# A change to a kernel

A Trainium2 kernel in raw Bass. Each change is traced through the code before it is run; then its result is given, and at the end why.

## The inputs

From the reference program:

~~~python
D_MODEL = 1024
BATCH = 1
SEQ = 256
DEPTH = 1
FOURIER_GROUPS = 4
FOURIER_GROUP_DIM = 128
D_FOURIER = FOURIER_GROUPS * FOURIER_GROUP_DIM
D_CONV = D_MODEL
CONV_WIDTH = 3
N_BRANCHES = 2
D_IN_PROJ = D_FOURIER + 3 * D_CONV + N_BRANCHES * D_MODEL
N_EXPERTS = 16
EC_CAPACITY = 2
D_EXPERT = 2048
N_MOD = 6
RMS_EPS = 1e-6
PLE_DIM = 256
EPS = 1e-6
LRU_WIDTH = 1024
LRU_BLOCKS = 8
LRU_BLOCK = LRU_WIDTH // LRU_BLOCKS
LRU_CONV = 4
LRU_C = 8.0
N_HEADS = 8
HEAD_DIM = 128
N_KV_HEADS = 2
GROUP = N_HEADS // N_KV_HEADS
ATTN_WIDTH = N_HEADS * HEAD_DIM
KV_WIDTH = N_KV_HEADS * HEAD_DIM
IDX_HEADS = 8
IDX_DIM = 64
TOPK_MAX = 256
Q_BLOCK = 128
N_BUCKETS = 32
MAX_DISTANCE = 128
D_FF = 3072
FFN_CONV = 3
IN_SPLITS = (LRU_WIDTH, LRU_WIDTH, ATTN_WIDTH, KV_WIDTH, KV_WIDTH,
             IDX_HEADS * IDX_DIM, IDX_DIM, IDX_HEADS, D_MODEL, D_MODEL)
IN_WIDTH = sum(IN_SPLITS)
DEPTH_3 = 2
N_MIXERS = 3
HEAD_DIM_3 = 64
N_HEADS_3 = D_MODEL // HEAD_DIM_3
D_FF_3 = 2816
def setup_inputs(seed=0):
    out = dict(first_inputs(seed))
    for name, value in second_inputs(seed + 1).items():
        if name != "x":
            out[name + "_2"] = value
    for name, value in third_inputs(seed + 2).items():
        if name != "x":
            out[name + "_3"] = value
    return out
def setup_inputs(seed=0):
    import zlib
    import numpy as np
    out = dict(_drawn_inputs(seed))
    spreads = {}
    factors = {'g_norm_mix': 3.415,
     'b_gate': 7.129,
     'g_norm_moe': 4.852,
     'b_router': 8.0,
     'lru_conv_b_2': 3.728,
     'lru_ba_2': 8.0,
     'lru_bx_2': 8.0,
     'q_norm_2': 7.429,
     'k_norm_2': 7.9,
     'ffn_conv_b_2': 8.0,
     'ple_norm_2': 6.779,
     'ffn1_norm_3': 8.0,
     'mix_norm_3': 8.0,
     'ffn2_norm_3': 8.0,
     'nsa_ck_pe_3': 8.0,
     'swa_sinks_3': 166.33,
     'final_norm_3': 186.408,
     'nsa_cv_pe_3': 8.0}
    for name, (base, spread) in spreads.items():
        noise = np.random.default_rng([zlib.crc32(name.encode()), seed]).standard_normal(out[name].shape)
        drawn = base * np.exp(spread * noise) if base else spread * noise
        out[name] = jnp.asarray(drawn.astype(out[name].dtype))
    for name, factor in factors.items():
        out[name] = (out[name] * factor).astype(out[name].dtype)
    return out
~~~

## The kernel

This version passes the check below. Parts that the changes do not touch are left out, as marked.

~~~python
from contextlib import ExitStack
import numpy as np
import concourse.bass as bass
from concourse import mybir
T, D = 256, 1024
P = 128
TT, DC = T // P, D // P
EPS = 1e-6
NEG = -1e30
NE, CAP, DE = 16, 32, 2048
F2, F3 = 3072, 2816
NSLOT, SLAB = 3, 4096
NCELL = 16
NB, BL, BS = 15, 32, 16
# ... lines 15 to 58 left out
    at, where, cols = 0, {}, []
# ... lines 60 to 80 left out
    at, where, rows = 0, {}, []
# ... lines 82 to 87 left out
class Plan:
# ... lines 89 to 95 left out
    def add(self, name, kinds, frees=(), times=1, split=0):
        self.split0[name], self.split_body[name] = self.splits, split
        self.splits += split * times
        for k in range(times):
            self.split_end += [self.batches + k * len(kinds) + f + 1 for f in frees[:split]]
        self.batch0[name], self.work0[name], self.slab0[name] = self.batches, self.works, self.slabs
        self.kinds[name], self.times[name] = kinds, times
        self.slab0_body[name] = len(frees)
        for k in range(times):
            self.slab_end += [self.batches + k * len(kinds) + f + 1 for f in frees]
        self.batches += times * len(kinds)
        self.works += times * kinds.count("W")
        self.slabs += times * len(frees)
    def done(self, name, i):
# ... lines 110 to 119 stand in the diff
        p.add(f"mod{m}a", "W", [0])
        p.add(f"mod{m}b", "W")
    p.add("norm0", "WWWW")
    p.add("uf", "WW", [1], split=1)
    p.add("dft_a", "WWWW")
    p.add("dft_b", "WW")
    for s in range(10):
        p.add(f"in{s}", "WW", [1], split=1)
# ... lines 128 to 134 left out
    p.add("norm1a", "WW")
# ... lines 136 to 138 left out
    p.add("norm1b", "WW")
    p.add("router", "WW")
# ... lines 141 to 169 left out
    p.add("w_out2", "AA", [0, 1])
# ... lines 171 to 175 left out
    p.add("ple", "WW" * 2 + "WWWW", [1, 3, 7], split=2)
    for n in range(4):
# ... lines 178 to 181 left out
        if n == 0:
            p.add("nsa_norm", "WWWW")
            p.add("nsa_kv0", "WW", [1], split=1)
            p.add("nsa_kv12", "WW" * 2, [1, 3], split=2)
            p.add("nsa_g", "W")
            p.add("nsa_rope_k", "W" * 3)
            p.add("nsa_q", "WWWW", [1, 3], split=2)
            p.add("nsa_rope", "W" * 4)
# ... lines 190 to 196 stand in the diff
            p.add("swa_kv", "W", [0], split=1)
# ... lines 198 to 204 stand in the diff
    fp32, fp32r, bf16 = mybir.dt.float32, mybir.dt.float32r, mybir.dt.bfloat16
    ALU = mybir.AluOpType
    ACT = mybir.ActivationFunctionType
    AX = mybir.AxisListType
    plan = make_plan()
    ctx = ExitStack()
    def sb(name, shape):
        return ctx.enter_context(nc.sbuf_tensor(name, shape, fp32))
    twins = {}
    def twinned(name, shape):
        with nc.sbuf_tensor(name, shape, fp32) as plain:
            pass
        twins[name] = ctx.enter_context(nc.sbuf_tensor(f"{name}_r", shape, fp32r))
        return plain
    def sem(name):
        return ctx.enter_context(nc.semaphore(name))
    n_const = sum(w for _, w in const_at.values())
    n_col = sum(w for _, w in col_at.values())
    n_row = sum(w for _, w in row_at.values())
# ... lines 224 to 231 left out
    A = [twinned(f"A{i}", [P, 2048]) for i in range(9) if i not in (1, 2)]
# ... lines 233 to 244 left out
    ident16 = ctx.enter_context(nc.sbuf_tensor("ident16", [P, P], bf16))
    masks16 = ctx.enter_context(nc.sbuf_tensor("masks16", [P, 2 * TT, T], bf16))
    causal16, window16 = masks16[:, 0:TT, :], masks16[:, TT:2 * TT, :]
# ... lines 248 to 251 left out
    def const(name, shape=None, **k):
        at, n = const_at[name]
        v = consts[:, at:at + n]
        return v.rearrange(shape, **k) if shape else v
    def col(name, i=0, n=1):
        return cols[:, col_at[name][0] + i:col_at[name][0] + i + n]
    def row(name):
        at, n = row_at[name]
        return rows[:, at:at + n]
    small_at = [0]
    def narrow(n):
        small_at[0] += n
        assert small_at[0] <= 640
        return small[:, small_at[0] - n:small_at[0]]
# ... lines 266 to 331 left out
    o_high, o_low = twins["hT"], fm(twins["A8"])
# ... lines 333 to 339 left out
    def split_areas(name, s):
# ... lines 341 to 354 left out
        if name.startswith("ffn3") and name.endswith("_end") and s >= 3:
# ... lines 356 to 372 left out
    p_gate = A[6][:, :].rearrange("p (h t n) -> p h t n", h=2, t=TT)
    q3 = fm(A[0])
# ... lines 375 to 381 stand in the diff
          A[5][:, 960:1920].rearrange("p (m g b) -> p m g b", m=16, g=4)]
    hid_c = [A[2][:, 1024:1084], A[2][:, 1084:1144]]
    kc = A[2][:, 1144:1264].rearrange("p (d g b) -> p d g b", d=2, g=4)
    vc = A[2][0:NB, 1264:1520]
    gate3 = narrow(96).rearrange("p (t b h) -> p t b h", t=TT, b=3)
    pc = A[6][:, 0:480].rearrange("p (t h b) -> p t h b", t=TT, h=16)
    cm, cr = (narrow(32).rearrange("p (t h) -> p t h", t=TT) for _ in range(2))
# ... lines 389 to 403 stand in the diff
    slab_loaded = [sem(f"slab_loaded{i}") for i in range(NSLOT)]
    cell_loaded = [sem(f"cell_loaded{i}") for i in range(NCELL)]
# ... lines 406 to 410 left out
    def filled(eng, name, i, it=0):
        eng.wait_ge(products_done, plan.done(name, i) + it * len(plan.kinds[name]))
# ... lines 413 to 419 left out
    def work_bank(name, i):
        return bank[4 + plan.work(name, i) % 4]
    def copied(eng, name, i, it=0):
        w = plan.work(name, i)
        eng.wait_ge(bank_copied[w % 4], w // 4 + 1 + it * (plan.kinds[name].count("W") // 4))
    def frees(ins, name, i):
        return ins.then_inc(bank_copied[plan.work(name, i) % 4], 1)
# ... lines 427 to 433 left out
    def wide(a, dim, n):
        shape = list(a.shape)
        assert shape[dim] == 1
        shape[dim] = n
        return a.broadcast_to(shape)
# ... lines 439 to 447 left out
    S = {n: sem(n) for n in names}
# ... lines 449 to 466 left out
    def cell_ready(eng, i, pair):
        eng.wait_ge(cell_loaded[i % NCELL], 48 * pair + 16 * (i // NCELL + 1))
# ... lines 469 to 472 left out
    def _(sp):
# ... lines 474 to 488 left out
        def gate_up(slot, w, f0, width):
            dst = ring[slot][:, :].rearrange("p (k n) -> p k n", k=8)
            gate = w[:, bass.ds(f0, 256)].rearrange("(k p) n -> p k n", p=P)
# ... lines 492 to 567 left out
        with sp.Fori(1, NE // 2 - 1) as pair:
            for i in range(48):
                sp.wait_ge(products_done, cell_used(i, pair))
# ... lines 571 to 607 left out
        def ffn3(n, w_gu, w_down):
            ffn_group(f"ffn3_{n}_first", w_gu, w_down, F3, 0)
            loop(f"ffn3_{n}", ffn_slab(f"ffn3_{n}", w_gu, w_down, F3, 512))
            end = f"ffn3_{n}_end"
            for s in range(3):
                load(end, s, gate_up(slot(end, s), w_gu, F3 - 768 + 256 * s, F3))
            load(end, 3, row_block(slot(end, 3), w_down, F3 - 768, 4))
            load(end, 4, row_block(slot(end, 4), w_down, F3 - 256, 2))
# ... lines 616 to 637 left out
    def _(pe):
        mm = nc.tensor.matmul
        def open_bank(name, i, it=0):
            w = plan.work(name, i)
            if w >= 4:
                pe.wait_ge(bank_copied[w % 4], w // 4 + it * (plan.kinds[name].count("W") // 4))
            return bank[4 + w % 4]
# ... lines 645 to 658 left out
        def h_parts(k, at=0, n=T):
            return h_high[:, k, at:at + n], h_low[:, k, at:at + n]
        def batch(ins):
            ins.then_inc(products_done, 1)
# ... lines 663 to 823 left out
        late = [open_bank("norm1b", g) for g in range(2)]
# ... lines 825 to 1121 left out
        def ffn3(n, k):
            raw_normT(k, f"ffnorm{n}")
            tiles = hidden_tiles(n)
            name = f"ffn3_{n}"
            ffn_first(name + "_first", k, tiles)
            ffn_loop(name, tiles + 4)
            ffn_end(name + "_end", tiles + 4 + 4 * plan.times[name], 6)
# ... lines 1129 to 1167 left out
        for d in range(2):
            last = mm(b[64 * d:64 * d + 64, 0:60], ck_w2[:, :], hid_c[0], start=True, stop=True,
                      tile_position=(0, 64 * d), skip_group_check=True)
        batch(last)
        b = open_bank("cmp_kv", 1)
        for g in range(4):
            last = mm(b[0:NB, g * 64:(g + 1) * 64], hid_c[1][:, g * NB:(g + 1) * NB], cv_w2[:, :],
# ... lines 1175 to 1178 left out
        for t in range(TT):
            b = open_bank("cmp_s", t)
            for m in range(8):
# ... lines 1182 to 1234 stand in the diff
        ffn3(2, 9)
        raw_normT(10, "swa_norm")
# ... lines 1237 to 1247 left out
        rope("swa_rope_k", 0, k4)
        for s in range(2):
            feature_major3("swa_q", 2 * s, s, h_parts)
        all_copied("swa_q", range(4))
        for i in range(4):
# ... lines 1253 to 1282 stand in the diff
    @block.scalar
    def _(act):
        run = nc.scalar.activation
        def copy_out(name, i, dst, n=512, scale=1.0, rows_=P, it=0):
            filled(act, name, i, it)
            frees(run(dst, work_bank(name, i)[0:rows_, 0:n], ACT.Copy, scale=scale), name, i)
        def squares(k):
            for t in range(TT):
                run(junk[:, t, :], x[:, t, :], ACT.Square, accum_out=ss[:, t:t + 1]).then_inc(S["squares_done"], 1)
        def part_squares(k, h):
            for t in range(TT):
                p = TT * h + t
                act.wait_ge(S["x_new"], x_parts(k, p + 1))
                run(acc[t][h][:, :], x[:, t, 512 * h:512 * h + 512], ACT.Square, scale=D ** -0.5,
                    accum_out=ss4[:, p:p + 1]).then_inc(S["squares_done"], 1)
        def raw_norm(k, name, gain):
            part_squares(k, 0)
            for g in range(4):
                filled(act, name, g)
                for c in range(2):
                    i = 2 * g + c
                    ins = run(h_high[:, i, :], work_bank(name, g)[:, c * T:(c + 1) * T], ACT.Identity,
                              scale=gain[:, i:i + 1])
                ins.then_inc(S["high_norm"], 1)
            part_squares(k, 1)
        def copy_rstd_row(k):
            n = R_NORMS.index(k)
            act.wait_ge(S["r_summed"], n + 1)
            run(r_row[:, :], bank[0][:, 0:T], ACT.Copy).then_inc(S["r_row_ready"], 1)
        def high(name, s, it=0):
# ... lines 1313 to 1316 left out
            for at, area in halves(name, s):
                run(area[:, :], w[:, at:at + area.shape[1]], ACT.Copy).then_inc(S["high_ready"], 1)
        def two(name, i, fn):
# ... lines 1320 to 1336 left out
        for g in range(4):
            filled(act, "norm0", g)
            for c in range(2):
                k = 2 * g + c
                for dst in (hT[:, k, :], h_high[:, k, :]):
                    ins = run(dst, work_bank("norm0", g)[:, c * T:(c + 1) * T], ACT.Identity,
                              scale=g_mix[:, k:k + 1], bias=modc[:, k:k + 1])
# ... lines 1344 to 1349 left out
        for i in range(2):
            filled(act, "dft_b", i)
            run(y_high[:, 2 * i:2 * i + 2, :].rearrange("p g t -> p (g t)"), work_bank("dft_b", i)[:, :],
                ACT.Copy).then_inc(S["y_high"], 1)
        for s in range(10):
# ... lines 1355 to 1360 left out
            for half in range(2):
# ... lines 1362 to 1365 left out
                if s >= 6:
                    i = 2 * (s - 6) + half
                    dst = (f_ga, f_gb)[i // 4]
                    two(f"in{s}", half, lambda f, b: run(dst[:, 2 * (i % 4) + f, :], b, ACT.Sigmoid,
                                                         bias=col("b_gate", 2 * i + f)))
# ... lines 1371 to 1380 left out
        for t in range(TT):
            act.wait_ge(S["x_new"], x_parts(1, 3 + t))
            run(acc[t][1][:, :], x[:, t, 512:D], ACT.Square, scale=D ** -0.5,
                accum_out=ss4[:, 2 + t:3 + t]).then_inc(S["squares_done"], 1)
# ... lines 1385 to 1391 left out
        run(logit[:, :, :], logit[:, :, :], ACT.Exp).then_inc(S["exp_ready"], 1)
# ... lines 1393 to 1402 left out
        run(sp_a, sp_a, ACT.Exp).then_inc(S["lam_exp_out"], 1)
# ... lines 1404 to 1408 left out
        for h in range(2):
            for t in range(TT):
# ... lines 1411 to 1413 left out
                for dst, src, total in ((acc[t][h][:, :], acc[t][h][:, :], ss4),
                                        (junk[:, t, part], x[:, t, part], sg4)):
                    run(dst, src, ACT.Square, scale=D ** -0.5,
                        accum_out=total[:, p:p + 1]).then_inc(S["squares_done"], 1)
# ... lines 1418 to 1443 left out
        run(l_t[:, :, :], l_t[:, :, :], ACT.Sqrt, scale=2.0).then_inc(S["mult_out"], 1)
# ... lines 1445 to 1478 left out
        for t in range(TT):
            act.wait_ge(S["att_in"], t + 1)
            for h in range(8):
                ins = run(att[t][:, h, :], att[t][:, h, :], ACT.Exp, bias=nm2[:, t, h:h + 1],
                          accum_out=rs2[:, t, h:h + 1])
# ... lines 1484 to 1491 left out
        def gate(b, fn, n):
# ... lines 1493 to 1523 left out
        for i in range(4):
            filled(act, "ple", i)
            frees(run(p_gate[:, i // 2, i % 2, :], work_bank("ple", i)[:, :], ACT.Sigmoid,
                      scale=rstd[:, i % 2:i % 2 + 1]), "ple", i)
        def ffn3(n, k, before, i):
            filled(act, before, i)
            name = f"ffn3_{n}"
            high(name + "_first", 0)
            raw_norm(k, f"ffnorm{n}", col("ffn1_norm_3" if n % 2 == 0 else "ffn2_norm_3", 8 * (n // 2), 8))
            tiles = hidden_tiles(n)
            ffn_first(name + "_first", name, k, ACT.Silu, tiles)
            ffn_loop(name, ACT.Silu, tiles + 4)
            ffn_end(name + "_end", 6, ACT.Silu, tiles + 4 + 4 * plan.times[name])
# ... lines 1537 to 1541 left out
        copy_out("nsa_kv0", 0, kraw[:, 0:2, :].rearrange("p g t -> p (g t)"))
        copy_out("nsa_kv0", 1, vraw[:, :, :].rearrange("p g t -> p (g t)"))
        copy_rstd_row(7)
        high("nsa_kv12", 1)
        for b in range(2):
            if b:
                high("nsa_q", 0)
            copy_out("nsa_kv12", 2 * b, kraw[:, 2 + 2 * b:4 + 2 * b, :].rearrange("p g t -> p (g t)"))
            filled(act, "nsa_kv12", 2 * b + 1)
            for t in range(TT):
                ins = run(v3[:, b, t, :], work_bank("nsa_kv12", 2 * b + 1)[:, t * T:(t + 1) * T], ACT.Identity,
                          scale=rstd[:, t:t + 1])
            frees(ins, "nsa_kv12", 2 * b + 1)
        filled(act, "nsa_g", 0)
        for t in range(TT):
            ins = run(gate3[:, t, :, :].rearrange("p b h -> p (b h)"), work_bank("nsa_g", 0)[:, 48 * t:48 * t + 48],
                      ACT.Sigmoid, scale=rstd[:, t:t + 1])
# ... lines 1559 to 1565 stand in the diff
        filled(act, "cmp_kv", 0)
        act.wait_ge(S["zeroed"], 2)
        for d in range(2):
            half = slice(64 * d, 64 * d + 64)
            ins = run(kc[half, d, :, :].rearrange("p g b -> p (g b)"), work_bank("cmp_kv", 0)[half, 0:60], ACT.Copy)
        frees(ins, "cmp_kv", 0)
# ... lines 1572 to 1598 stand in the diff
        raw_norm(10, "swa_norm", col("mix_norm_3", 8, 8))
        high("swa_q", 0)
        filled(act, "swa_kv", 0)
        run(k4, work_bank("swa_kv", 0)[:, 0:T], ACT.Copy)
        act.wait_ge(S["rstd_ready"], norm_no(10))
        for t in range(TT):
            ins = run(v4[:, t, :], work_bank("swa_kv", 0)[:, T + t * P:T + (t + 1) * P], ACT.Identity,
                      scale=rstd[:, t:t + 1])
        frees(ins, "swa_kv", 0)
# ... lines 1608 to 1633 stand in the diff
    def _(pool):
        pool.dma_start(cols[:, :], dram("cols")).then_inc(cols_loaded, 16)
# ... lines 1636 to 1640 left out
        first = [(x[:, :, :], dram("x").rearrange("(t p) d -> p t d", p=P)), (consts[:, :], dram("consts"))]
        assert 16 * len(first) == N_FIRST
        loaded(pool, "mod0a", 0)
        for dst, src in first:
# ... lines 1645 to 1653 left out
        loads = [(rows[:, :], wide(dram("rows"), 0, P)), (masks_in, dram("masks")),
# ... lines 1655 to 1674 left out
        pool.dma_start(row("gate_m"), wide(dram("final_norm"), 0, P)).then_inc(S["final_row_in"], 16)
# ... lines 1676 to 1678 left out
    def _(dve):
        v = nc.vector
        link = Chain(dve, "dve")
# ... lines 1682 to 1694 left out
        def low(name, s, it=0):
            slot = (plan.slab0[name] + s) % NSLOT
            for half, (at, area) in enumerate(halves(name, s)):
                dve.wait_ge(S["high_ready"], 2 * split_number(name, s, it) - 1 + half)
                part = slice(at, at + area.shape[1])
# ... lines 1700 to 1785 left out
        for half in range(2):
# ... lines 1787 to 1867 left out
        v.tensor_tensor(logit[:, :, :], logit[:, :, :], wide(rmax[:, :].rearrange("p (t a) -> p t a", a=1), 2, NE),
                        ALU.subtract).then_inc(S["logit_ready"], 1)
# ... lines 1870 to 1938 left out
        for half in range(2):
# ... lines 1940 to 2026 left out
        for i in range(5):
# ... lines 2028 to 2031 left out
            v.reciprocal(r[:, :], r[:, :]).then_inc(S["msq_ready"], 1)
# ... lines 2033 to 2061 left out
        for t in range(TT):
# ... lines 2063 to 2072 left out
            v.tensor_reduce(nm2[:, t, :], att[t][:, :, :], AX.X, ALU.max, negate=True).then_inc(S["att_in"], 1)
        for t in range(TT):
            for i in (2 * t, 2 * t + 1):
                copied(dve, "gate_a", i)
                filled(dve, "lru_out", i)
                two = slice(2 * i, 2 * i + 2)
# ... lines 2079 to 2085 left out
        for i in range(4):
            copied(dve, "gate_b", i)
            filled(dve, "attn_out", i)
            two = slice(2 * i, 2 * i + 2)
# ... lines 2090 to 2176 left out
        def ffn3(n, k, following=None):
            name = f"ffn3_{n}"
            low_norm(k, f"ffnorm{n}", col("ffn1_norm_3" if n % 2 == 0 else "ffn2_norm_3", 8 * (n // 2), 8))
            rstd_diag(k)
            tiles = hidden_tiles(n)
            ffn_first(name + "_first", name, k, gate_tile, tiles)
            ffn_loop(name, gate_tile, tiles + 4)
            ffn_end(name + "_end", 6, gate_tile, tiles + 4 + 4 * plan.times[name])
            if following:
                low(following, 0)
            add_parts(k + 1, name + "_end", (7, 8), rstd_half)
        def rope_tables(k):
            rstd_row_in(k)
            v.tensor_tensor(cos_r[:, :], const("rope_cos"), r_row[:, :], ALU.mult)
            v.tensor_tensor(sin_r[:, :], const("rope_sin"), r_row[:, :], ALU.mult).then_inc(S["rope_table"], 1)
            dve.wait_ge(S["rope_table"], 1 + (k == 10))
        def rope(name, i, a, n):
            filled(dve, name, i)
            sin, cos = (a_[:, :].rearrange("p (a t) -> p a t", a=1) for a_ in (sin_r, cos_r))
            if n > 1:
                sin, cos = wide(sin, 1, n), wide(cos, 1, n)
            t_ = tmp[i % 2][:, 0:n * T].rearrange("p (c t) -> p c t", c=n)
            frees(v.tensor_tensor(t_, work_bank(name, i)[:, 0:n * T].rearrange("p (c t) -> p c t", c=n), sin,
                                  ALU.mult), name, i)
# ... lines 2201 to 2218 stand in the diff
        low("nsa_kv12", 0)
        low("nsa_kv12", 1)
        rope_tables(7)
        low("nsa_q", 0)
# ... lines 2223 to 2225 left out
        low("nsa_q", 1)
        dve.wait_ge(S["rope_ready"], 3)
        v.memset(kc[:, :, :, :], 0.0).then_inc(S["zeroed"], 1)
        for half in range(2):
            part = slice(64 * half, 64 * half + 64)
            v.tensor_copy(kp[0:64, half:4:2, :], kraw[part, 0:2, :])
            v.tensor_copy(kp[64:128, half:4:2, 0:T - 1], kraw[part, 0:2, 1:T])
            r_part = r_row[part, :].rearrange("p (a t) -> p a t", a=1)
            v.tensor_tensor(vp[0:64, half:4:2, :], vraw[part, :, :], wide(r_part, 1, 2), ALU.mult)
            ins = v.tensor_tensor(vp[64:128, half:4:2, 0:T - 1], vraw[part, :, 1:T],
                                  wide(r_part[:, :, 1:T], 1, 2), ALU.mult)
        link(ins)
        for i, (src, pe_) in enumerate(((kp, "nsa_ck_pe_3"), (vp, "nsa_cv_pe_3"))):
            for a in range(2):
                win = src[:, :, BS * a:BS * a + BS * NB].rearrange("p g (b m two) -> p m g b two", b=NB, two=2)
                bias = wide(wide(col(pe_, 8 * a, 8).rearrange("p (m a b) -> p m a b", a=1, b=1), 2, 4), 3, NB)
                for m in range(8):
                    ins = v.tensor_tensor(xb[i][:, 8 * a + m, :, :], win[:, m, :, :, 0], bias[:, m, :, :], ALU.add)
# ... lines 2244 to 2253 stand in the diff
            copied(dve, "nsa_q", i)
            rope("nsa_rope", i, q3[:, 2 * i:2 * i + 2, :], 2)
# ... lines 2256 to 2276 stand in the diff
        link(v.tensor_tensor(cr[:, :, :], cr[:, :, :], gate3[:, :, 0, :], ALU.mult))
        link(v.tensor_tensor(pc[:, :, :, :].rearrange("p t h b -> p (t h) b"), pc[:, :, :, :].rearrange("p t h b -> p (t h) b"),
                             wide(cr[:, :, :].rearrange("p t (h a) -> p (t h) a", a=1), 2, NB), ALU.mult))
        for t in range(TT):
            ins = v.tensor_tensor(pc[:, t, :, :], pc[:, t, :, :],
                                  wide(const("cmp_one", "p (t a b) -> p t a b", t=TT, a=1)[:, t, :, :], 1, 16),
                                  ALU.mult)
        ins.then_inc(S["cmp_ready"], 1)
        def attention_low(name, i, n, m):
            dve.wait_ge(S["o_high"], n)
# ... lines 2287 to 2302 stand in the diff
        ffn3(1, 8, "ffn3_2_first")
        ffn3(2, 9, "swa_kv")
        low_norm(10, "swa_norm", col("mix_norm_3", 8, 8))
        rstd_diag(10)
        low("swa_q", 0)
        low("swa_q", 1)
# ... lines 2309 to 2311 left out
        frees(v.tensor_tensor(tmp[0][:, 0:T], work_bank("swa_rope_k", 0)[:, 0:T], sin_r[:, :], ALU.mult),
              "swa_rope_k", 0)
# ... lines 2314 to 2353 stand in the diff
        ffn3(3, 11)
        dve.wait_ge(S["x_new"], x_parts(12, 4))
        mean(12)
        dve.wait_ge(S["final_row_in"], 16)
        for t in range(TT):
            v.scalar_tensor_tensor(xn[:, t, :], x[:, t, :], rstd[:, t:t + 1], row("gate_m"), ALU.mult, ALU.mult)\
                .then_inc(S["out_ready"], 1)
    ctx.close()
# ... lines 2362 to 2390 left out
~~~

## The check

Each version is built for the chip and then run in the instruction-level simulator with its race detector on. The run must end, and the outputs must be finite and agree with the reference within bounds. A version can fail by a data race, a semaphore race, a deadlock, NaN or inf, wrong values, a read of memory that it has not written, or a refusal by the build. The simulator fills memory that was never written with NaN and refuses most reads of bytes that still belong to an earlier tile.

## Change 1, to the kernel above

~~~diff
--- before.py
+++ after.py
@@ -110,10 +110,17 @@
         return self.batch0[name] + i + 1
     def work(self, name, i):
         return self.work0[name] + self.kinds[name][:i].count("W")
-def pair_scores(m, n_s, n_w):
-    return 0 if m == 0 else n_s + (n_s + n_w) * (m - 1)
-def pair_rest(m, n_s, n_w):
-    return n_s + (n_s + n_w) * m + (n_s if m < 7 else 0)
+def nsa_at(m, part, i=0):
+    if part == "scores":
+        return i if m == 0 else nsa_at(m - 1, "first") + 3 * i
+    first = 2 + 8 * m
+    if part == "turned":
+        return first + (1 + i + i // 2 if m < 7 else i)
+    return first + {"first": 0, "cmp": 6, "out": 7}[part] - (2 if m == 7 else 0)
+def swa_at(m, part, i=0):
+    if part == "scores":
+        return 0 if m == 0 else 4 * m - 3
+    return 4 * m + 1 + (1 if m < 7 else 0) + (i if part == "turned" else 2)
 def make_plan():
     p = Plan()
     for m in range(4):
@@ -190,7 +197,7 @@
             p.add("cmp_hid", "WW", [1])
             p.add("cmp_kv", "WW")
             p.add("cmp_s", "WW")
-            p.add("nsa_heads", "AAAA" + ("AAAA" + "WWWWWW") * 7 + "WWWWWW")
+            p.add("nsa_heads", "AA" + ("AWWAWW" + "WW") * 7 + "WWWWWW")
             p.add("nsa_out", "AA", [0, 1], split=2)
         if n == 2:
             p.add("swa_norm", "WWWW")
@@ -198,7 +205,7 @@
             p.add("swa_rope_k", "W")
             p.add("swa_q", "WWWW", [1, 3], split=2)
             p.add("swa_rope", "W" * 4)
-            p.add("swa_heads", "AA" + ("AA" + "WWW") * 7 + "WWW")
+            p.add("swa_heads", "A" + ("A" + "WWW") * 7 + "WWW")
             p.add("swa_out", "AA", [0, 1], split=2)
     return p
 def network(nc, dram, out, const_at, col_at, row_at):
@@ -375,7 +382,7 @@
     kraw = A[1][:, 0:1536].rearrange("p (c t) -> p c t", t=T)
     vraw = A[1][:, 1536:2048].rearrange("p (c t) -> p c t", t=T)
     v3 = A[2][:, 0:1024].rearrange("p (b t n) -> p b t n", b=2, t=TT)
-    kd = [A[i][:, :].rearrange("p (g d t) -> p g d t", g=4, d=2) for i in (3, 4)]
+    kk = [A[3][:, at:at + 1024].rearrange("p (g t) -> p g t", g=4) for at in (0, 1024)]
     kp = A[4][:, 0:1024].rearrange("p (g t) -> p g t", g=4)
     vp = A[4][:, 1024:2048].rearrange("p (g t) -> p g t", g=4)
     xb = [A[5][:, 0:960].rearrange("p (m g b) -> p m g b", m=16, g=4),
@@ -389,15 +396,20 @@
     p3 = [A[a][:, 512 * i:512 * i + 512].rearrange("p (d s) -> p d s", d=2) for a in (7, 1) for i in range(4)]
     pT3 = [AB[:, 512 * i:512 * i + 384] for i in range(4)]
     pcT = AB[0:NB, 2048:2560]
-    nm3 = [narrow(2) for _ in range(8)]
-    rs3 = [narrow(2) for _ in range(8)]
-    rw3 = [narrow(2) for _ in range(8)]
+    nm3, rs3, rw3 = (narrow(16).rearrange("p (m b t d) -> p m b t d", m=2, b=2, t=2) for _ in range(3))
     v4 = A[2][:, 0:256].rearrange("p (t n) -> p t n", t=TT)
     k4 = A[1][:, 0:256]
-    kd4 = A[3][:, 0:1024].rearrange("p (g d t) -> p g d t", g=2, d=2)
-    sk = [narrow(2) for _ in range(4)]
+    kk4 = A[3][:, 0:512].rearrange("p (g t) -> p g t", g=2)
+    sk = narrow(8).rearrange("p (m t d) -> p m t d", m=2, t=2)
+    sink_neg = narrow(16)
+    def seen(t):
+        return P * (t + 1)
+    def scores_of(pair, t):
+        return bank_pair[pair][:, :].rearrange("p (d n) -> p d n", d=2)[:, :, P * t:P * t + seen(t)]
     skew = nc.dram_tensor("bias_rows", [P * 8 * 512], fp32, kind="Internal").ap()
-    bank = [ctx.enter_context(nc.psum_tensor(f"bank{i}", [P, 512], fp32)) for i in range(8)]
+    bank_pair = [ctx.enter_context(nc.psum_tensor(f"bank_pair{i}", [P, 1024], fp32)) for i in range(2)]
+    bank = [pair[:, at:at + 512] for pair in bank_pair for at in (0, 512)]
+    bank += [ctx.enter_context(nc.psum_tensor(f"bank{i}", [P, 512], fp32)) for i in range(4, 8)]
     acc = [[bank[0], bank[1]], [bank[2], bank[3]]]
     products_done = sem("products_done")
     bank_copied = [sem(f"bank_copied{i}") for i in range(4)]
@@ -1182,53 +1194,60 @@
                 last = mm(b[:, 2 * m * NB:(2 * m + 2) * NB], q3[:, m, t * P:(t + 1) * P], kc[:, :, m // 2, :],
                           start=True, stop=True)
             batch(last)
-        def masked_scores(b, m, t, keys, neg):
-            both = b[:, :].rearrange("p (d s) -> p d s", d=2)
-            mm(both, q3[:, m, t * P:(t + 1) * P], keys, start=True, stop=False)
-            batch(mm(both, ident16[:, :], wide(neg[:, t:t + 1, :], 1, 2), start=False, stop=True))
-        def nsa_scores(m):
-            for br in range(2):
-                for t in range(TT):
-                    s = 2 * br + t
-                    if m:
-                        pe.wait_ge(S["exp3_done"], 4 * (m - 1) + s + 1)
-                    masked_scores(bank[s], m, t, kd[br][:, m // 2, :, :], causal16)
+        def head_scores(pair, m, keys):
+            for t in range(TT):
+                for d in range(2):
+                    half = slice(64 * d, 64 * d + 64)
+                    last = mm(bank[2 * pair + d][:, P * t:P * t + seen(t)], q3[half, m, t * P:(t + 1) * P],
+                              keys[half, 0:seen(t)], start=False, stop=True, tile_position=(64 * d, 0),
+                              skip_group_check=True)
+            batch(last)
+        def nsa_scores(m, br):
+            if m:
+                pe.wait_ge(S["exp3_done"], 2 * (m - 1) + br + 1)
+            for d in range(2):
+                mm(bank[2 * br + d][:, :].rearrange("p (a n) -> p a n", a=2)[:, :, 0:P], ident16[:, :],
+                   wide(causal16[:, 0:1, 0:P], 1, 2), start=True, stop=False, skip_group_check=True)
+            head_scores(br, m, kk[br][:, m // 2, :])
         pe.wait_ge(S["masks16_ready"], 2)
-        nsa_scores(0)
+        for br in range(2):
+            nsa_scores(0, br)
         for m in range(8):
             g = m // 2
-            n = pair_rest(m, 4, 6)
-            if m < 7:
-                nsa_scores(m + 1)
             for br in range(2):
-                pe.wait_ge(S["p3_ready"], 4 * m + 2 * br + 2)
+                if m < 7:
+                    nsa_scores(m + 1, br)
+                pe.wait_ge(S["p3_ready"], 2 * m + br + 1)
                 for d in range(2):
-                    b = open_bank("nsa_heads", n + 2 * br + d)
+                    b = open_bank("nsa_heads", nsa_at(m, "turned", 2 * br + d))
                     batch(causal_blocks(b, lambda t: p3[4 * (m % 2) + 2 * br + t][:, d, :]))
             if m == 0:
                 pe.wait_ge(S["cmp_ready"], 1)
-            b = open_bank("nsa_heads", n + 4)
+            b = open_bank("nsa_heads", nsa_at(m, "cmp"))
             for d in range(2):
                 for t in range(TT):
                     last = nc.tensor.transpose(b[0:NB, d * T + t * P:d * T + (t + 1) * P], pc[:, t, 2 * m + d, :],
                                                ident)
             batch(last)
-            b = open_bank("nsa_heads", n + 5)
-            for i in range(5):
-                copied(pe, "nsa_heads", n + i)
+            b = open_bank("nsa_heads", nsa_at(m, "out"))
+            copied(pe, "nsa_heads", nsa_at(m, "cmp"))
+            side = [dict(tile_position=(0, 64 * d), skip_group_check=True) for d in range(2)]
+            o = [b[64 * d:64 * d + 64, 0:T] for d in range(2)]
+            o_late = [b[64 * d:64 * d + 64, P:T] for d in range(2)]
+            vg = slice(g * 64, (g + 1) * 64)
             for d in range(2):
-                o = b[64 * d:64 * d + 64, 0:T]
-                o_late = b[64 * d:64 * d + 64, P:T]
-                k = dict(tile_position=(0, 64 * d), skip_group_check=True)
-                mm(o, vc[:, g * 64:(g + 1) * 64], pcT[:, d * T:(d + 1) * T], start=True, stop=False, **k)
-                for br in range(2):
-                    pt = pT3[2 * br + d]
-                    mm(o, v3[:, br, 0, g * 64:(g + 1) * 64], pt[:, 0:T], start=False, stop=False, **k)
-                    last = mm(o_late, v3[:, br, 1, g * 64:(g + 1) * 64], pt[:, T:T + P], start=False,
-                              stop=(br == 1), **k)
+                mm(o[d], vc[:, vg], pcT[:, d * T:(d + 1) * T], start=True, stop=False, **side[d])
+            for br in range(2):
+                for d in range(2):
+                    copied(pe, "nsa_heads", nsa_at(m, "turned", 2 * br + d))
+                for d in range(2):
+                    mm(o[d], v3[:, br, 0, vg], pT3[2 * br + d][:, 0:T], start=False, stop=False, **side[d])
+                for d in range(2):
+                    last = mm(o_late[d], v3[:, br, 1, vg], pT3[2 * br + d][:, T:T + P], start=False,
+                              stop=(br == 1), **side[d])
             batch(last)
         for m in range(8):
-            copied(pe, "nsa_heads", pair_rest(m, 4, 6) + 5)
+            copied(pe, "nsa_heads", nsa_at(m, "out"))
         for s in range(2):
             to_acc3("nsa_out", s, o_high, o_low)
         ffn3(1, 8)
@@ -1253,30 +1272,33 @@
             rope("swa_rope", i, pairs(q3, i))
         pe.wait_ge(S["rope_ready"], 12)
         def swa_scores(m):
+            if m >= 2:
+                pe.wait_ge(S["exp3_done"], 16 + m - 1)
             for t in range(TT):
-                if m >= 2:
-                    pe.wait_ge(S["exp3_done"], 32 + 2 * (m - 2) + t + 1)
-                masked_scores(bank[2 * (m % 2) + t], m, t, kd4[:, m // 4, :, :], window16)
+                for d in range(2):
+                    mm(bank[2 * (m % 2) + d][:, P * t:P * t + seen(t)], ident16[:, :], window16[:, t, 0:seen(t)],
+                       start=(t == 0), stop=False, skip_group_check=True)
+            head_scores(m % 2, m, kk4[:, m // 4, :])
         swa_scores(0)
         for m in range(8):
-            n, g = pair_rest(m, 2, 3), m // 4
+            g = m // 4
             if m < 7:
                 swa_scores(m + 1)
-            pe.wait_ge(S["p3_ready"], 32 + 2 * m + 2)
+            pe.wait_ge(S["p3_ready"], 16 + m + 1)
             for d in range(2):
-                b = open_bank("swa_heads", n + d)
+                b = open_bank("swa_heads", swa_at(m, "turned", d))
                 batch(causal_blocks(b, lambda t: p3[2 * (m % 2) + t][:, d, :]))
-            b = open_bank("swa_heads", n + 2)
+            b = open_bank("swa_heads", swa_at(m, "out"))
             for d in range(2):
-                copied(pe, "swa_heads", n + d)
-                k = dict(tile_position=(0, 64 * d), skip_group_check=True)
-                pt = pT3[d]
-                mm(b[64 * d:64 * d + 64, 0:T], v4[:, 0, g * 64:(g + 1) * 64], pt[:, 0:T], start=True, stop=False, **k)
-                last = mm(b[64 * d:64 * d + 64, P:T], v4[:, 1, g * 64:(g + 1) * 64], pt[:, T:T + P],
-                          start=False, stop=True, **k)
+                copied(pe, "swa_heads", swa_at(m, "turned", d))
+            for late in range(2):
+                for d in range(2):
+                    last = mm(b[64 * d:64 * d + 64, P * late:T], v4[:, late, g * 64:(g + 1) * 64],
+                              pT3[d][:, T * late:T + P * late], start=(late == 0), stop=(late == 1),
+                              tile_position=(0, 64 * d), skip_group_check=True)
             batch(last)
         for m in range(8):
-            copied(pe, "swa_heads", pair_rest(m, 2, 3) + 2)
+            copied(pe, "swa_heads", swa_at(m, "out"))
         for s in range(2):
             to_acc3("swa_out", s, o_high, o_low)
         ffn3(3, 11)
@@ -1559,7 +1581,7 @@
         frees(ins, "nsa_g", 0)
         high("nsa_q", 1)
         for i in range(4):
-            copy_out("nsa_q", i, q3[:, 2 * i:2 * i + 2, :].rearrange("p g t -> p (g t)"))
+            copy_out("nsa_q", i, q3[:, 2 * i:2 * i + 2, :].rearrange("p g t -> p (g t)"), scale=64 ** -0.5)
         for i in range(2):
             filled(act, "cmp_hid", i)
             frees(run(hid_c[i], work_bank("cmp_hid", i)[:, 0:60], ACT.Gelu_apprx_tanh), "cmp_hid", i)
@@ -1572,27 +1594,29 @@
         copy_out("cmp_kv", 1, vc, n=T, rows_=NB)
         act.wait_ge(S["cmp_in"], 1)
         run(pc[:, :, :, :], pc[:, :, :, :], ACT.Exp).then_inc(S["cmp_exp"], 1)
-        def exps(b, slot, n):
+        def exps(pair, par, slot, n):
             act.wait_ge(S["max3_ready"], n)
+            for t in range(TT):
+                for d in range(2):
+                    ins = run(p3[slot + t][:, d, 0:seen(t)], bank[2 * pair + d][:, P * t:P * t + seen(t)], ACT.Exp,
+                              bias=nm3[:, par[0], par[1], t, d:d + 1], accum_out=rs3[:, par[0], par[1], t, d:d + 1])
+            ins.then_inc(S["exp3_done"], 1)
+        def nsa_exps(m, br):
+            exps(br, (m % 2, br), 4 * (m % 2) + 2 * br, 2 * m + br + 1)
+        for br in range(2):
+            nsa_exps(0, br)
+        for m in range(8):
             for d in range(2):
-                ins = run(p3[slot][:, d, :], b[:, d * T:(d + 1) * T], ACT.Exp,
-                          scale=64 ** -0.5, bias=nm3[slot][:, d:d + 1], accum_out=rs3[slot][:, d:d + 1])
-            ins.then_inc(S["exp3_done"], 1)
-        for s in range(4):
-            exps(bank[s], s, s + 1)
-        for m in range(8):
-            n = pair_rest(m, 4, 6)
-            for s in range(4):
-                copy_out("nsa_heads", n + s, pT3[s][:, :], n=384)
-            copy_out("nsa_heads", n + 4, pcT, rows_=NB)
+                copy_out("nsa_heads", nsa_at(m, "turned", d), pT3[d][:, :], n=384)
+            copy_out("nsa_heads", nsa_at(m, "cmp"), pcT, rows_=NB)
             if m < 7:
-                for s in range(4):
-                    exps(bank[s], 4 * ((m + 1) % 2) + s, 4 * (m + 1) + s + 1)
-            filled(act, "nsa_heads", n + 5)
-            run(o_high[:, m, :], work_bank("nsa_heads", n + 5)[:, 0:T], ACT.Copy).then_inc(S["o_high"], 1)
+                for br in range(2):
+                    nsa_exps(m + 1, br)
+            filled(act, "nsa_heads", nsa_at(m, "out"))
+            run(o_high[:, m, :], work_bank("nsa_heads", nsa_at(m, "out"))[:, 0:T], ACT.Copy).then_inc(S["o_high"], 1)
             if m >= 6:
                 high("nsa_out", m - 6)
-        ffn3(1, 8, "nsa_heads", pair_rest(7, 4, 6) + 5)
+        ffn3(1, 8, "nsa_heads", nsa_at(7, "out"))
         ffn3(2, 9, "ffn3_1_end", 1)
         filled(act, "ffn3_2_end", 1)
         high("swa_kv", 0)
@@ -1608,26 +1632,22 @@
         copy_rstd_row(10)
         high("swa_q", 1)
         for i in range(4):
-            copy_out("swa_q", i, q3[:, 2 * i:2 * i + 2, :].rearrange("p g t -> p (g t)"))
+            copy_out("swa_q", i, q3[:, 2 * i:2 * i + 2, :].rearrange("p g t -> p (g t)"), scale=64 ** -0.5)
         def swa_exps(m):
-            for t in range(TT):
-                slot = 2 * (m % 2) + t
-                n = 32 + 2 * m + t + 1
-                act.wait_ge(S["max3_ready"], n)
-                run(sk[slot], sk[slot], ACT.Exp)
-                exps(bank[slot], slot, n)
+            act.wait_ge(S["max3_ready"], 16 + m + 1)
+            run(sk[:, m % 2, :, :], sk[:, m % 2, :, :], ACT.Exp)
+            exps(m % 2, (0, m % 2), 2 * (m % 2), 16 + m + 1)
         swa_exps(0)
         for m in range(8):
-            n = pair_rest(m, 2, 3)
             for d in range(2):
-                copy_out("swa_heads", n + d, pT3[d][:, :], n=384)
+                copy_out("swa_heads", swa_at(m, "turned", d), pT3[d][:, :], n=384)
             if m < 7:
                 swa_exps(m + 1)
-            filled(act, "swa_heads", n + 2)
-            run(o_high[:, m, :], work_bank("swa_heads", n + 2)[:, 0:T], ACT.Copy).then_inc(S["o_high"], 1)
+            filled(act, "swa_heads", swa_at(m, "out"))
+            run(o_high[:, m, :], work_bank("swa_heads", swa_at(m, "out"))[:, 0:T], ACT.Copy).then_inc(S["o_high"], 1)
             if m >= 6:
                 high("swa_out", m - 6)
-        ffn3(3, 11, "swa_heads", pair_rest(7, 2, 3) + 2)
+        ffn3(3, 11, "swa_heads", swa_at(7, "out"))
         for h in range(2):
             part_squares(12, h)
     @block.gpsimd
@@ -2201,18 +2221,25 @@
             link(v.tensor_tensor(a, a, cos, ALU.mult))
             copied(dve, name, i)
             v.tensor_tensor(a, a, t_, ALU.add).then_inc(S["rope_ready"], 1)
-        def row_max(name, i, b, slot):
+        def row_max(name, i, pair, par):
             filled(dve, name, i)
-            link(v.tensor_reduce(nm3[slot], b[:, :].rearrange("p (d s) -> p d s", d=2), AX.X,
-                                 ALU.max, negate=True))
-            v.tensor_scalar(nm3[slot], nm3[slot], 64 ** -0.5, None, ALU.mult).then_inc(S["max3_ready"], 1)
-        def weigh(n, slot, gate):
-            dve.wait_ge(S["exp3_done"], n)
-            link(v.reciprocal(rw3[slot], rs3[slot]))
-            link(v.tensor_tensor(rw3[slot], rw3[slot], gate, ALU.mult))
-            v.tensor_tensor(p3[slot][:, :, :], p3[slot][:, :, :],
-                            wide(rw3[slot].rearrange("p (d a) -> p d a", a=1), 2, T), ALU.mult)\
-                .then_inc(S["p3_ready"], 1)
+            for t in range(TT):
+                ins = v.tensor_reduce(nm3[:, par[0], par[1], t, :], scores_of(pair, t), AX.X, ALU.max, negate=True)
+            return ins
+        def nsa_max(m, br):
+            row_max("nsa_heads", nsa_at(m, "scores", br), br, (m % 2, br)).then_inc(S["max3_ready"], 1)
+        def weigh(par, slot):
+            for t in range(TT):
+                p = p3[slot + t][:, :, 0:seen(t)]
+                ins = v.tensor_tensor(p, p, wide(rw3[:, par[0], par[1], t, :].rearrange("p (d a) -> p d a", a=1), 2,
+                                                 seen(t)), ALU.mult)
+            ins.then_inc(S["p3_ready"], 1)
+        def nsa_weigh(m, br):
+            dve.wait_ge(S["exp3_done"], 2 * m + br + 1)
+            rw = rw3[:, m % 2, br, :, :]
+            link(v.reciprocal(rw, rs3[:, m % 2, br, :, :]))
+            link(v.tensor_tensor(rw, rw, gate3[:, :, 1 + br, 2 * m:2 * m + 2], ALU.mult))
+            weigh((m % 2, br), 4 * (m % 2) + 2 * br)
         ffn3(0, 6, "nsa_kv0")
         low_norm(7, "nsa_norm", col("mix_norm_3", 0, 8))
         rstd_diag(7)
@@ -2244,10 +2271,9 @@
         ins.then_inc(S["cmp_x_ready"], 1)
         dve.wait_ge(S["cmp_x_ready"], 1)
         for br in range(2):
-            link(v.memset(A[3 + br][:, :], 0.0))
             for half in range(2):
                 for d in range(2):
-                    ins = v.tensor_copy(kd[br][64 * d:64 * d + 64, half:4:2, d, :],
+                    ins = v.tensor_copy(kk[br][64 * d:64 * d + 64, half:4:2, :],
                                         kraw[64 * half:64 * half + 64, 2 + 2 * br:4 + 2 * br, :])
         link(ins)
         for i in range(4):
@@ -2256,21 +2282,17 @@
         copied(dve, "nsa_g", 0)
         for t in range(TT):
             filled(dve, "cmp_s", t)
-            frees(v.tensor_scalar(pc[:, t, :, :].rearrange("p h b -> p (h b)"), work_bank("cmp_s", t)[:, 0:240],
-                                  64 ** -0.5, None, ALU.mult), "cmp_s", t)
+            frees(v.tensor_tensor(pc[:, t, :, :], work_bank("cmp_s", t)[:, 0:240].rearrange("p (h b) -> p h b", b=NB),
+                                  wide(const("cmp_neg", "p (t a b) -> p t a b", t=TT, a=1)[:, t, :, :], 1, 16),
+                                  ALU.add), "cmp_s", t)
         for t in range(TT):
             copied(dve, "cmp_s", t)
-        for t in range(TT):
-            ins = v.tensor_tensor(pc[:, t, :, :], pc[:, t, :, :],
-                                  wide(const("cmp_neg", "p (t a b) -> p t a b", t=TT, a=1)[:, t, :, :], 1, 16),
-                                  ALU.add)
-        link(ins)
         link(v.reduce_max(cm[:, :, :], pc[:, :, :, :], AX.X))
         v.tensor_tensor(pc[:, :, :, :].rearrange("p t h b -> p (t h) b"), pc[:, :, :, :].rearrange("p t h b -> p (t h) b"),
                         wide(cm[:, :, :].rearrange("p t (h a) -> p (t h) a", a=1), 2, NB),
                         ALU.subtract).then_inc(S["cmp_in"], 1)
-        for s in range(4):
-            row_max("nsa_heads", s, bank[s], s)
+        for br in range(2):
+            nsa_max(0, br)
         dve.wait_ge(S["cmp_exp"], 1)
         link(v.reduce_sum(cr[:, :, :], pc[:, :, :, :], AX.X))
         link(v.reciprocal(cr[:, :, :], cr[:, :, :]))
@@ -2287,16 +2309,18 @@
             frees(v.tensor_tensor(o_low[:, m, :], work_bank(name, i)[:, 0:T], o_high[:, m, :].bitcast(fp32),
                                   ALU.subtract), name, i)
         for m in range(8):
-            for s in range(4):
-                br, t = s // 2, s % 2
-                weigh(4 * m + s + 1, 4 * (m % 2) + s, gate3[:, t, 1 + br, 2 * m:2 * m + 2])
-            if m:
-                attention_low("nsa_heads", pair_rest(m - 1, 4, 6) + 5, m, m - 1)
-            if m < 7:
-                for s in range(4):
-                    row_max("nsa_heads", pair_scores(m + 1, 4, 6) + s, bank[s], 4 * ((m + 1) % 2) + s)
+            for br in range(2):
+                nsa_weigh(m, br)
+                if m and br:
+                    attention_low("nsa_heads", nsa_at(m - 1, "out"), m, m - 1)
+                if m < 7:
+                    nsa_max(m + 1, br)
+            for d in range(2):
+                i = nsa_at(m, "turned", 2 + d)
+                filled(dve, "nsa_heads", i)
+                frees(v.tensor_copy(pT3[2 + d][:, :], work_bank("nsa_heads", i)[:, 0:384]), "nsa_heads", i)
         low("nsa_out", 0)
-        attention_low("nsa_heads", pair_rest(7, 4, 6) + 5, 8, 7)
+        attention_low("nsa_heads", nsa_at(7, "out"), 8, 7)
         low("nsa_out", 1)
         low("ffn3_1_first", 0)
         add_parts(8, "nsa_out", (0, 1), 1.0)
@@ -2314,40 +2338,33 @@
         link(v.tensor_tensor(k4, k4, cos_r[:, :], ALU.mult))
         copied(dve, "swa_rope_k", 0)
         link(v.tensor_tensor(k4, k4, tmp[0][:, 0:T], ALU.add))
-        link(v.memset(kd4[:, :, :, :], 0.0))
         for half in range(2):
             for d in range(2):
-                ins = v.tensor_copy(kd4[64 * d:64 * d + 64, half, d, :], k4[64 * half:64 * half + 64, :])
+                ins = v.tensor_copy(kk4[64 * d:64 * d + 64, half, :], k4[64 * half:64 * half + 64, :])
         ins.then_inc(S["rope_ready"], 1)
+        v.tensor_scalar(sink_neg, row("sinks"), -1.0, None, ALU.mult)
         for i in range(4):
             copied(dve, "swa_q", i)
             rope("swa_rope", i, q3[:, 2 * i:2 * i + 2, :], 2)
         def swa_max(m):
-            sinks = row("sinks")[:, 2 * m:2 * m + 2]
-            for t in range(TT):
-                slot = 2 * (m % 2) + t
-                filled(dve, "swa_heads", pair_scores(m, 2, 3) + t)
-                link(v.tensor_reduce(nm3[slot], bank[slot][:, :].rearrange("p (d s) -> p d s", d=2),
-                                     AX.X, ALU.max))
-                link(v.scalar_tensor_tensor(nm3[slot], nm3[slot], 64 ** -0.5, sinks, ALU.mult, ALU.max))
-                link(v.tensor_tensor(sk[slot], sinks, nm3[slot], ALU.subtract))
-                v.tensor_scalar(nm3[slot], nm3[slot], -1.0, None, ALU.mult).then_inc(S["max3_ready"], 1)
+            nm, two = nm3[:, 0, m % 2, :, :], slice(2 * m, 2 * m + 2)
+            of = lambda a: wide(a[:, two].rearrange("p (t d) -> p t d", t=1), 1, TT)
+            link(row_max("swa_heads", swa_at(m, "scores"), m % 2, (0, m % 2)))
+            link(v.tensor_tensor(nm, nm, of(sink_neg), ALU.min))
+            v.tensor_tensor(sk[:, m % 2, :, :], nm, of(row("sinks")), ALU.add).then_inc(S["max3_ready"], 1)
         swa_max(0)
         for m in range(8):
-            for t in range(TT):
-                slot = 2 * (m % 2) + t
-                dve.wait_ge(S["exp3_done"], 32 + 2 * m + t + 1)
-                link(v.tensor_tensor(rw3[slot], rs3[slot], sk[slot], ALU.add))
-                link(v.reciprocal(rw3[slot], rw3[slot]))
-                v.tensor_tensor(p3[slot][:, :, :], p3[slot][:, :, :],
-                                wide(rw3[slot].rearrange("p (d a) -> p d a", a=1), 2, T), ALU.mult)\
-                    .then_inc(S["p3_ready"], 1)
-            if m:
-                attention_low("swa_heads", pair_rest(m - 1, 2, 3) + 2, 8 + m, m - 1)
+            rw = rw3[:, 0, m % 2, :, :]
+            dve.wait_ge(S["exp3_done"], 16 + m + 1)
+            link(v.tensor_tensor(rw, rs3[:, 0, m % 2, :, :], sk[:, m % 2, :, :], ALU.add))
+            link(v.reciprocal(rw, rw))
+            weigh((0, m % 2), 2 * (m % 2))
             if m < 7:
                 swa_max(m + 1)
+            if m:
+                attention_low("swa_heads", swa_at(m - 1, "out"), 8 + m, m - 1)
         low("swa_out", 0)
-        attention_low("swa_heads", pair_rest(7, 2, 3) + 2, 16, 7)
+        attention_low("swa_heads", swa_at(7, "out"), 16, 7)
         low("swa_out", 1)
         low("ffn3_3_first", 0)
         add_parts(11, "swa_out", (0, 1), 1.0)
~~~

### Trace

1. Hunks in order, no judgement.
 - `nsa_at`, `swa_at` replace `pair_scores`, `pair_rest` (batch indices).
 - Plan strings of `nsa_heads` and `swa_heads`.
 - `kd` (A3, A4) becomes `kk` (both halves of A3).
 - `nm3`, `rs3`, `rw3`, `sk` become blocks; `sink_neg` is new; `kk4` replaces `kd4`; PSUM banks 0-3 become two `bank_pair` tensors.
 - PE: NSA scores as two 64-row matmuls per t into banks 2br+d, with the mask matmul first; new interleaving of the heads; then the same for SWA.
 - ACT: q scaled by 1/8 at the copy, `exps` per pair, pT3[2..3] no longer copied by ACT.
 - DVE: `row_max`, `weigh`, `kk` copies, `cmp_s` evacuation, pT3[2..3] copies, sink arithmetic.

2. NSA indices. The kinds are "AA", seven times "AWWAWWWW", then six W: 64 batches. Scores of m=0 are 0, 1. For m=1 they are 2 and 5, the A positions at offsets 0 and 3. Turned for m=0 is 2+{1,2,4,5}=3,4,6,7; cmp 8, out 9. Middle m=3: first 26, scores of m=4 at 26 and 29, turned 27,28,30,31, cmp 32, out 33. Last m=7: turned 58..61, cmp 62, out 63. PE issues scores(m+1,0), two turned, scores(m+1,1), two turned, cmp, out, which is the same order. `nsa_at(7, "first")` would be 56, but only m-1 up to 6 asks for it. W count is 48, as before, so later bank numbers do not move.

3. SWA indices: "A", seven "AWWW", "WWW", 32 batches. Scores: 0, 1, 5, ..., 25. m=0: turned 2,3, out 4. m=7: 4*7+1=29, turned 29,30, out 31. They agree.

4. Does each score bank hold correct data? For NSA the mask writes columns 0:128 and 256:384 of bank 2br+d with `start=True`. Scores t=0 go to 0:128, t=1 to 128:384, all `start=False`. The Trainium skill's PSUM page says first_mm clears the bits of the whole bank on the written quadrants (all four here), and a later matmul adds where the bit is set and overwrites where it is clear. Columns 128:256 are overwritten with keys 0:128 of t=1, unmasked and legitimately so. Columns 256:384 are keys 128:256 of t=1, whose causal block equals the t=0 diagonal block used. In SWA the t=0 mask starts, t=1 mask at 128:384 meets clear bits and overwrites, then scores add. Correct.

5. Can the 64-row tiles collide? d=0 uses rows 0-63 and bank 2p, d=1 rows 64-127 and bank 2p+1. The same page forbids different row tiles in one bank at one time; these have different banks. The mask matmuls occupy all rows and cannot overlap a tile they share rows with. One increment on the last matmul suffices, since the TensorE page says matmuls complete in program order.

6. Operands: `kk[br][64*d...]` is a copy of the same key head in both halves, and `q3[half, m]` is head 2m+d. Formerly zeros in the other half did this. Each kk branch is [P,4,256], 1024 columns, so A3's 2048 are exactly full. All read rows are written by the four copies per branch; no zeros are needed. kk4 likewise, written from k4 after a `link`.

7. `bank[0..3]` are now APs, and `[:, :]`, slicing and rearrange work on them. Each matmul stays within 512 columns of one bank. Total is 2*2+4=8 banks. `scores_of` reads two banks in one DVE instruction; the advanced-details page allows a multi-bank PSUM read.

8. Semaphore values. max3_ready, exp3_done and p3_ready rise once per (m,br): 2m+br+1, 16 in all. PE waits exp3_done >= 2(m-1)+br+1 before overwriting pair br: that is exps(m-1,br), itself behind the max. SWA: 16+m+1 each; PE for m waits 16+m-1, which is exps(m-2), the previous user of pair m%2. m=7 waits 22, exps(5). Good.

9. Does moving two bank copies to DVE make a semaphore race? Works of m are 6m..6m+5. For work w, `open_bank` waits bank_copied[w%4] >= w//4 before filling, and the copier waits `filled`. So increments on one semaphore remain serial whichever engine makes them. Closed by `pe.wait_ge(bank_copied[w % 4], ...)`.

10. Deadlock in NSA, m=3. turned0, 1 need turned2, 3 of m=2, copied by DVE at the end of its trip 2. turned2 needs cmp(2), ACT. turned3 needs out(2), freed by `attention_low` after weigh(3,1), which needs exps(3,1), done in ACT's trip 2, and o_high 3, the end of that trip. DVE then waits scores(4,1), which PE issues after turned0,1 and before turned2. Then DVE copies turned2,3. ACT's copy of cmp(3) follows, exps(4,*) need maxes already issued, and o_high(3) needs out(3). No cycle. m=0 adds `cmp_ready`, which DVE produces before the head loop, after maxes for batches 0 and 1. m=7 has no scores and flows on.

11. SWA: turned0(m) needs out(m-2), freed in DVE trip m-1; turned1(m) and out(m) need ACT copies of m-1. `swa_max(m+1)` before `attention_low(m-1)` waits for scores(m+1), which PE issues after out(m-1), not dependent on that free. No cycle.

12. Reuse hazards. pT3[2..3] of m+1 are written after `filled` turned(m+1), later in PE order than out(m), their reader. p3 slots of m+1 were transposed for m-1, before the turned(m) batches ACT has waited on. rs3 of m-1 was read before p3_ready(m-1). nm3 for m+1 is written after exp3_done of m, past exps(m-1). sk likewise.

13. Unwritten bytes: p3 for t=0 is written only in columns 0:128. The body of `causal_blocks` is left out; its 384 output columns are three 128-blocks, and `pt[:, T:T+P]` feeds `o_late` only, so block (t=0, keys 128:256) has no place. `row_max` and `weigh` stop at `seen(t)`.

14. Arithmetic. q3 is scaled before rotation; rotation is linear, so scores carry 1/8. `exps` drops scale and nm3 is the plain negated max. cmp_s drops its scale and adds cmp_neg straight from PSUM: one PSUM input, legal. Its [P,16,15] view matches h*15+b. The `copied` waits cover the removed link before `reduce_max`. Sinks: nm=min(-max,-sink), sk=nm+sink=sink-max(max,sink). This equals the old form. sink_neg is separated from its reader by the links in `rope`.

15. Gate shape: `gate3[:, :, 1 + br, 2m:2m+2]` is [P,2,2], as rw is. Output matmuls: d halves lie in different quadrants, so the two starts do not clear each other; the late slice with late=0 is 0:256, with late=1 256:384.

16. Space: `narrow` before: 24 pieces of 2 plus 4 of 2 = 56. Now 48+8+16=72, growth 16 against the assert of 640; the total cannot be formed because its other callers are left out. SBUF does not grow.

17. Weighing: indices, bits, counts and wait order all close. The riskiest new access is the row-tiled `start=False` score write over partly masked columns, closed by the mask matmul with `start=True` in each bank. The residual risk is the `narrow` assert and the left-out `causal_blocks`. The forecast is a pass.

Verdict before the run: it passes the check (chance of passing: 86 in 100).

### Result

The version passed the check. It also gave the right result on a Trainium2 chip.

## Why change 1 passed

A near version deadlocked:

~~~text
DeadlockException: Deadlock detected!
simulate(): machine quiescent with 48 timeline(s) still parked — deadlock:
  core 0 I-11896: parked on SemWait { wait: SyncWait { sync_type: semaphore, id: 100, ant_name: Some("products_done"), wait_mode: sem_ge_imm, wait_value: Some(774), wait_reg: None }, receive_overhead_ns: 8 }
  core 0 I-12567: parked on SemWait { wait: SyncWait { sync_type: semaphore, id: 134, ant_name: Some("mean_ready"), wait_mode: sem_ge_imm, wait_value: Some(8), wait_reg: None }, receive_overhead_ns: 35 }
[cut]
~~~

From that version to this one:

~~~diff
--- before.py
+++ after.py
@@ -2312,4 +2312,6 @@
             for br in range(2):
                 nsa_weigh(m, br)
+                if m and br:
+                    attention_low("nsa_heads", nsa_at(m - 1, "out"), m, m - 1)
                 if m < 7:
                     nsa_max(m + 1, br)
@@ -2318,6 +2320,4 @@
                 filled(dve, "nsa_heads", i)
                 frees(v.tensor_copy(pT3[2 + d][:, :], work_bank("nsa_heads", i)[:, 0:384]), "nsa_heads", i)
-            if m:
-                attention_low("nsa_heads", nsa_at(m - 1, "out"), m, m - 1)
         low("nsa_out", 0)
         attention_low("nsa_heads", nsa_at(7, "out"), 8, 7)
~~~

The weak point is the move of two `pT3` copies to the vector engine while that engine also frees the head output's bank. Counted within `nsa_heads`, head m fills work batches 6m to 6m+5: four turned, cmp, out. The fourth turned batch is 6m+3 and shares its bank with 6m-1, which is out(m-1). `open_bank` holds the tensor engine there until out(m-1) is freed.

Only `attention_low("nsa_heads", nsa_at(m - 1, "out"), m, m - 1)` frees it. In the passing version that call stands under `if m and br:`, before the vector engine's `filled(dve, "nsa_heads", i)` for the same turned batch. Its own inputs, `o_high` and the out batch, come from the previous head.

The near version puts the call after those copies. From m=1, batch 9 waits for batch 5 to be freed, while the vector engine waits for batch 9 before it can free batch 5. The message reports a quiescent machine with 48 timelines parked, one on `products_done` at 774 and one on `mean_ready` at 8. Neither is shown to be a member of the cycle; they are likely waits downstream or on its edge. The deciding rule, reuse of a bank after four work batches, comes from the code.

The trace in hindsight. Step 10 decided it: it found that the fourth turned batch needs out(2) and that `attention_low` frees it after weigh(3,1). The recount agrees: batch 6*3+3=21 needs batch 17, which is out(2), and the call precedes the copy. Step 17 named the partly masked score write as riskiest; the near run points to step 10's bank order instead. Step 13 rested on the left-out `causal_blocks`, and step 16 on left-out `narrow` callers; the pass settles both for the simulator, and the right result on the chip agrees.

To carry over. When a bank's evacuation moves to an engine that also frees an earlier batch in that bank rotation, check that the earlier free is issued before the wait for the later fill.
